# A change to a kernel

A Trainium2 kernel in raw Bass. Each change is traced through the code before it is run; then its result is given, and at the end why.

## The inputs

From the reference program:

~~~python
D_MODEL = 2048
BATCH = 1
SEQ = 256
DEPTH = 2
N_META = 16
N_A = DEPTH // 2
N_B = DEPTH - N_A
HG_KDIM = 128
HG_HEADS = D_MODEL // HG_KDIM
HG_FDIM = HG_HEADS * HG_KDIM
HG_VDIM = D_MODEL // HG_HEADS
CHUNK = 64
FOX_HEADS = 16
FOX_HDIM = D_MODEL // FOX_HEADS
Q_BLOCK = 128
EPS = 1e-6
MASK_VALUE = -1e30
DEPTH_2 = 1
HYENA_WIDTH = 1024
HYENA_ORDER = 2
HYENA_EMB = 33
HYENA_FILTER_HIDDEN = 64
HYENA_FAST_DECAY = 0.3
HYENA_SLOW_DECAY = 1.5
HYENA_TARGET = 1e-2
MLSTM_WIDTH = 1024
MLSTM_HEADS = 4
MLSTM_HEAD_DIM = MLSTM_WIDTH // MLSTM_HEADS
MLSTM_CHUNK = 128
N_MLSTM_GATES = 4 * MLSTM_HEADS
SHORT_CONV = 3
SHORT_CONV_CH = 3 * HYENA_WIDTH + 2 * MLSTM_WIDTH
IN_COLS = SHORT_CONV_CH + 2 * MLSTM_WIDTH + N_MLSTM_GATES + 2 * D_MODEL
FFN_HIDDEN = -(-8 * D_MODEL // (3 * 256)) * 256
RMS_EPS = 1e-6
_drawn_inputs = setup_inputs
def setup_inputs(seed=0):
    out = dict(first_inputs(seed))
    for name, value in second_inputs(seed + 1).items():
        if name != "x":
            out[name + "_2"] = value
    return out
def setup_inputs(seed=0):
    import zlib
    import numpy as np
    out = dict(_drawn_inputs(seed))
    spreads = {}
    factors = {'gamma_lb': 6.844,
     'a_norm': 3.129,
     'a_out_norm': 4.174,
     'kv_norm': 8.0,
     'fox_b_f': 4.451,
     'fox_k_norm': 8.0,
     'b_norm': 8.0,
     'b_q_norm': 8.0,
     'filt_freq1_2': 30.072,
     'filt_freq2_2': 30.968,
     'norm1_w_2': 8.0,
     'w_in_2': 3.483,
     'conv_w_2': 3.466,
     'conv_b_2': 64.0,
     'filt_w1_2': 3.624,
     'filt_b1_2': 4.386,
     'filt_w2_2': 3.616,
     'filt_b2_2': 8.0,
     'filt_w3_2': 3.584,
     'hyena_bias_2': 5.976,
     'mlstm_gate_bias_2': 64.0,
     'w_branch_a_2': 3.52,
     'w_branch_b_2': 64.0,
     'w_out_2': 3.473,
     'norm2_w_2': 64.0,
     'w_gate_up_2': 33.992,
     'w_down_2': 34.008}
    for name, (base, spread) in spreads.items():
        noise = np.random.default_rng([zlib.crc32(name.encode()), seed]).standard_normal(out[name].shape)
        drawn = base * np.exp(spread * noise) if base else spread * noise
        out[name] = jnp.asarray(drawn.astype(out[name].dtype))
    for name, factor in factors.items():
        out[name] = (out[name] * factor).astype(out[name].dtype)
    return out
~~~

## The kernel

This version passes the check below. Parts that the changes do not touch are left out, as marked.

~~~python
from contextlib import ExitStack
import numpy as np
import concourse.bass as bass
from concourse import mybir
F32 = mybir.dt.float32
F32R = mybir.dt.float32r
U32 = mybir.dt.uint32
ALU = mybir.AluOpType
ACT = mybir.ActivationFunctionType
X = mybir.AxisListType.X
P = 128
D = 2048
NT = D // P
META, SEQ = 16, 256
T = META + SEQ
HEADS = 16
HW = 1024
HT = HW // P
MH = 4
FFN = 5632
FT = FFN // P
# ... lines 22 to 25 left out
RING = 4
CHUNK = 1024
GROUP = 4
# ... lines 29 to 39 left out
TWO_PI_C = float(np.float32(2 * np.pi - TWO_PI_A - TWO_PI_B))
ROUND = 1.5 * 2 ** 23
PI_BELOW = 3.1415925
# ... lines 43 to 53 stand in the diff
        return self.c0 + gg * self.k_chunks + c
    def slot(self, gg, c):
        return self.first(gg, c) % RING
    def index(self, p, gg, c):
        return p * (2 * self.k_chunks) + self.first(gg, c)
    def landings(self, p, gg, c):
        return p * (2 * self.k_chunks // RING) + (self.first(gg, c) // RING + 1)
class Mini:
    def __init__(self, tok0, tokens):
        self.c0, self.tok0, self.tokens = Product.chunks, tok0, tokens
        self.use0 = list(Product.uses)
# ... lines 65 to 85 stand in the diff
    n_chunks = Product.chunks
    assert n_chunks % RING == 0 and tuple(stream.shape) == (n_chunks, P, CHUNK)
    pieces = {"a_in": 4, "a_out": 4, "kv": 4, "b_in": 4, "b_out": HEADS, "w2": 4, "branches": 4, "out2": 4,
# ... lines 89 to 91 left out
    for name, n in pieces.items():
        piece0[name], total = total, total + n
        x_split[name] = total
    with ExitStack() as ctx:
        sems = {}
        def S(name):
            if name not in sems:
                sems[name] = ctx.enter_context(nc.semaphore(name))
            return sems[name]
        def sb(stack, name, shape, dt=F32):
            return stack.enter_context(nc.sbuf_tensor(name, shape, dt))
        raw = [sb(ctx, f"raw{i}", [P, CHUNK]) for i in range(RING)]
        hi = [sb(ctx, f"hi{i}", [P, CHUNK], F32R) for i in range(RING)]
        lo = [sb(ctx, f"lo{i}", [P, CHUNK], F32R) for i in range(RING)]
# ... lines 106 to 108 left out
        small = sb(ctx, "small", [P, 2, T])
# ... lines 110 to 114 left out
        PS = ctx.enter_context(nc.psum_tensor("PS", [P, 8, 512], F32))
# ... lines 116 to 134 left out
        with ExitStack() as ph:
            y_win = sb(ph, "y_win", [P, 2, 2, 512])
            y_FB = sb(ph, "y_FB", [P, 2, 2, 512])
            y_SUM = sb(ph, "y_SUM", [P, 2, 512])
            y_K = sb(ph, "y_K", [P, 2, 2, 512])
            y_U = sb(ph, "y_U", [P, 2, 512])
# ... lines 141 to 148 stand in the diff
            AV = sb(ph, "AV", [P, NT, T])
            AZ = sb(ph, "AZ", [P, NT, T])
            AB = sb(ph, "AB", [P, NT, T])
            a_m = sb(ph, "a_m", [P, 2, T])
            gam = sb(ph, "gam", [P, 7, NT])
# ... lines 154 to 158 left out
        with ExitStack() as ph:
            BK = sb(ph, "BK", [P, NT, T])
            BV = sb(ph, "BV", [P, NT, T])
            BQ = sb(ph, "BQ", [P, NT, SEQ])
            BZ = sb(ph, "BZ", [P, NT, SEQ])
# ... lines 164 to 180 left out
        with ExitStack() as ph:
            MG = sb(ph, "MG", [P, 2 * NT, SEQ])
            HY = sb(ph, "HY", [P, 3 * HT, SEQ])
            MO = sb(ph, "MO", [P, HT, SEQ])
            with ExitStack() as sub:
                MV = sb(sub, "MV", [P, HT, SEQ])
                QK = sb(sub, "QK", [P, 2 * HT, SEQ])
                ml_m = sb(sub, "ml_m", [P, 2, 2, SEQ])
                dftm = sb(sub, "dftm", [P, 4, 2, SEQ])
                m_C = sb(sub, "m_C", [P, 16])
            with ExitStack() as sub:
                w3_0 = sb(sub, "w3_0", [FILT, 4, 512])
# ... lines 193 to 203 stand in the diff
        for name in ("a_in", "a_out", "kv", "b_in", "w2", "out2", "gate_up"):
            prod[name].x_ready = piece0[name]
        prod["br_b"].x_ready = piece0["branches"]
        prod["br_a"].x_ready = piece0["branches"] + 2
        prod["b_in"].full_rms = True
        sums_after = [prod["a_in"], prod["kv"], prod["w2"], prod["gate_up"], prod["down"]]
# ... lines 210 to 212 left out
        hi_ready, lo_ready, chunk_used = S("hi_ready"), S("lo_ready"), S("chunk_used")
        bank_free = [S("bank_free0"), S("bank_free1")]
        def group_done(eng, q, p, gg):
# ... lines 216 to 221 stand in the diff
                    if then is before and c in early:
                        early[c]()
# ... lines 224 to 244 stand in the diff
            def weights(slot, chunk_at):
                sp.dma_start(raw[slot][:, :].unsqueeze(1), stream.rearrange("c p n -> p c n")[:, chunk_at, :])\
                    .then_inc(landed[slot], 16)
# ... lines 248 to 258 left out
            for q in range(4):
                sp.wait_ge(S("result_ready"), q + 1)
                sp.dma_start(out[:, 4 * q:4 * q + 4, :], H[:, 4 * q:4 * q + 4, META:]).then_inc(S("stored"), 16)
            sp.wait_ge(S("stored"), 64)
        @block.gpsimd
        def _(gp):
# ... lines 265 to 268 left out
            def fold_squares(i, scratch, n):
                for half in range(2):
                    gp.wait_ge(S("squares"), 4 * i + 2 * half + 2)
# ... lines 272 to 276 left out
                gp.tensor_tensor(t, t, scratch[:, 8:12, 0:n], ALU.add).then_inc(S("squares_adding"), 1)
                gp.wait_ge(S("squares_adding"), 3 * i + 3)
                t = scratch[:, 0:2, 0:n]
                gp.tensor_tensor(t, t, scratch[:, 2:4, 0:n], ALU.add).then_inc(S("squares_folded"), 1)
# ... lines 281 to 304 left out
        def _(act):
# ... lines 306 to 312 left out
            def chunk(q, p, gg, c):
# ... lines 314 to 316 left out
                act.activation(hi[s][:, :], raw[s][:, :], ACT.Copy).then_inc(hi_ready, 1)
            def mini(m):
                for c in range(2):
                    k = m.c0 + c
                    act.wait_ge(landed[k % RING], 16 * (k // RING + 1))
                    act.wait_ge(chunk_used, k + 1)
# ... lines 323 to 331 stand in the diff
            def squares(q, scratch, tok0, n):
                act.activation(scratch[:, 4 * q:4 * q + 4, 0:n], H[:, 4 * q:4 * q + 4, tok0:tok0 + n],
                               ACT.Square).then_inc(S("squares"), 1)
            def scaled_input(name, i, scratch, tok0, n):
                act.wait_ge(chunk_used, prod[name].c0 + RING)
                for q in range(4):
                    act.wait_ge(S("xg_ready"), 16 * i[0] + 4 * q + 4)
                    act.activation(XH[:, 4 * q:4 * q + 4, 0:n], scratch[:, 4 * q:4 * q + 4, 0:n], ACT.Copy)\
# ... lines 340 to 352 left out
            def a_piece(k):
                def do():
                    act.wait_ge(S("xg_ready"), 4 * k + 4)
                    act.activation(XH[:, 4 * k:4 * k + 4, :], AB[:, 4 * k:4 * k + 4, :], ACT.Copy).then_inc(S("xh_ready"), 1)
# ... lines 357 to 373 left out
            def with_log(after, quarter):
                def both(p, gg):
                    after(p, gg)
                    if gg == 0:
                        act.wait_ge(S("a_forget"), 4 * quarter + 4)
                        act.activation(AB[:, 4 * quarter:4 * quarter + 4, :], AF[:, 4 * quarter:4 * quarter + 4, :],
                                       ACT.Ln).then_inc(S("a_log"), 1)
                return both
            tail = follow(act, q, chunk, lambda: None,
                          [(2, fs[0]), (2, fs[1])] + [(1, with_log(fs[2 + i // 2], i)) for i in range(4)], a_mid,
                          early=a_early)
# ... lines 385 to 391 left out
            def a_mix():
# ... lines 393 to 396 left out
                for i in range(HEADS + 2):
                    if i + 1 < HEADS:
                        a_exps(i + 1)
                    if i < HEADS:
# ... lines 401 to 404 left out
                        act.activation(a_VT[s][:, 0:256], PS[:, s, 128:384], ACT.Copy).then_inc(S("a_v"), 1)
                        act.activation(a_VT[s][0:16, 256:384], PS[0:16, s, 0:128], ACT.Copy).then_inc(S("a_v"), 1)
                    if i >= 2:
# ... lines 408 to 412 left out
                        act.activation(AQ[:, h, :], PS[:, 7, 0:T], ACT.Copy).then_inc(S("a_oe"), 1)
# ... lines 414 to 416 left out
                for g in range(4):
                    act.wait_ge(S("a_gated"), g + 1)
                    act.activation(XH[:, 4 * g:4 * g + 4, :], AQ[:, 4 * g:4 * g + 4, :], ACT.Copy)\
                        .then_inc(S("xh_ready"), 1)
            follow(act, prod["a_out"], chunk, a_mix, [(2, nothing)])
            follow(act, prod["kv"], chunk, lambda: scaled_input("kv", (1, 1), AB, 0, T), [(4, nothing)],
                   lambda: rms(1, T))
            mini(prod["fl"])
            def b_mid():
                act.wait_ge(S("f_abs"), 1)
                own(act.activation(F_row[:, 2, :], F_row[:, 1, :], ACT.Exp, scale=-1.0))
# ... lines 428 to 434 stand in the diff
                    if h >= 2:
                        act.wait_ge(S("b_sum"), h - 1)
                    act.activation(b_SQ[h % 2][:, 0:T], BK[:, h, :], ACT.Square).then_inc(S("b_sq"), 1)
                    act.activation(b_SQ[h % 2][:, T:T + SEQ], BQ[:, h, :], ACT.Square).then_inc(S("b_sq"), 1)
# ... lines 439 to 443 left out
                for i in range(HEADS + 2):
                    if i < HEADS:
# ... lines 446 to 449 left out
                        act.activation(b_VT[s][:, 0:256], PS[:, 4, 128:384], ACT.Copy).then_inc(S("b_v"), 1)
                        act.activation(b_VT[s][0:16, 256:384], PS[0:16, 4, 0:128], ACT.Copy).then_inc(S("b_v"), 1)
# ... lines 452 to 456 left out
                    if 1 <= i <= HEADS:
# ... lines 458 to 461 left out
                        act.activation(b_PT[h % 2][:, 0:256], PS[:, 6, 0:256], ACT.Copy).then_inc(S("b_pta"), 1)
                    if i >= 2:
                        h = i - 2
                        act.wait_ge(S("b_y"), h + 1)
# ... lines 466 to 477 stand in the diff
                act.wait_ge(S("m_gates_scaled"), 1)
                for d in range(2):
                    for k in range(2):
                        r = 32 * (2 * d + k)
                        act.activation(MR[:, d, k, :], small[r:r + MH, 0, 0:SEQ], ACT.Identity,
# ... lines 483 to 493 left out
                act.activation(m_C[:, :], PS[:, 2, 0:16], ACT.Copy).then_inc(S("m_c"), 1)
# ... lines 495 to 511 left out
                def turned(u):
                    act.wait_ge(S("y_ut"), u + 1)
                    act.activation(y_U[:, :, :], PS[:, 2:4, :], ACT.Copy).then_inc(S("y_u"), 1)
# ... lines 515 to 525 left out
                    turned(u)
                for k in range(4):
                    src = (MO if k < 2 else HY)[:, 4 * (k % 2):4 * (k % 2) + 4, :]
# ... lines 529 to 561 stand in the diff
        def _(dve):
            n_self = [0]
            def own(ins, name=None, count=None):
                if name is None:
# ... lines 566 to 574 left out
            def chunk(q, p, gg, c):
# ... lines 576 to 580 left out
            def mini(m):
                for c in range(2):
# ... lines 583 to 585 left out
                    dve.tensor_tensor(lo[k % RING][:, :], raw[k % RING][:, :], hi[k % RING][:, :].bitcast(F32),
                                      ALU.subtract).then_inc(lo_ready, 1)
            def nothing(p, gg):
# ... lines 589 to 600 stand in the diff
                        .then_inc(S("xg_ready"), 1)
            def residual(q, gain, scratch, tok0, n):
# ... lines 603 to 608 stand in the diff
                        gained(2 * p + gg, gain, scratch, tok0, n)
                return after
            def scaled_input(name, gain, scratch, tok0, n, missing):
                for k in range(4 - missing, 3):
                    gained(k, gain, scratch, tok0, n)
# ... lines 614 to 618 left out
            def lo_piece(name, k, src, n):
                dve.wait_ge(S("xh_ready"), piece0[name] + k + 1)
                dve.tensor_tensor(XL[:, 4 * k:4 * k + 4, 0:n], src, XH[:, 4 * k:4 * k + 4, 0:n].bitcast(F32),
                                  ALU.subtract).then_inc(S("xl_ready"), 1)
# ... lines 623 to 644 left out
            def a_piece(k):
                def do():
                    dve.wait_ge(S(f"h_landed{k}"), 16)
                    gained(k, "a_norm", AB, 0, T)
                    lo_piece("a_in", k, AB[:, 4 * k:4 * k + 4, :], T)
# ... lines 650 to 652 left out
            def a_mid():
# ... lines 654 to 657 left out
                dve.tensor_tensor(gam[:, 1, :], g0, gam[:, 0, :], ALU.subtract).then_inc(S("gam_diff"), 1)
                dve.tensor_tensor(gam[:, 2, :], g1, gam[:, 0, :], ALU.subtract).then_inc(S("gam_diff"), 1)
# ... lines 660 to 664 left out
            def forget(quarter):
                hs = range(4 * quarter, 4 * quarter + 4)
                evacuate = scaled(q, AV, 4) if quarter < 2 else scaled(q, AZ, 6)
                def after(p, gg):
                    evacuate(p, gg)
                    if gg == 0:
                        if quarter == 0:
                            dve.wait_ge(S("masks_a_landed"), 16)
                        dve.wait_ge(S("a_act"), 8)
                        for h in hs:
                            dve.tensor_scalar(AF[:, h, :], AF[:, h, :], gam[:, 6, h:h + 1], gam[:, 5, h:h + 1],
                                              ALU.mult, ALU.add).then_inc(S("a_forget"), 1)
                        dve.wait_ge(S("a_log"), quarter + 1)
                        dve.tensor_scalar(AF[:, 4 * quarter:4 * quarter + 4, :], AF[:, 4 * quarter:4 * quarter + 4, :],
                                          -1.0, 1.0, ALU.mult, ALU.add).then_inc(S("a_keys"), 1)
                        for h in hs:
                            dve.tensor_tensor_scan(AB[:, h, :], a_m[:, 1, :], AB[:, h, :], 0.0, ALU.mult, ALU.add)\
                                .then_inc(S("a_summed"), 1)
                return after
            tail = follow(dve, q, chunk, lambda: None, [(2, scaled(q, AQ, 0)), (2, scaled(q, AF, 2))]
                          + [(1, forget(i)) for i in range(4)], a_mid,
                          early=a_early)
            def a_diffs(h):
# ... lines 688 to 690 left out
                chunks = AB[:, h, META:].rearrange("p (c t) -> p c t", c=4)
                middle = AB[:, h, META + 31::64].unsqueeze(2).to_broadcast([P, 4, 64])
                last = AB[:, h, META + 63::64].unsqueeze(2).to_broadcast([P, 4, 64])
                dve.tensor_tensor(w[:, 0, META:].rearrange("p (c t) -> p c t", c=4), chunks, middle, ALU.subtract)\
                    .then_inc(S("a_diff"), 1)
                dve.tensor_copy(w[:, 0, 0:META], AB[:, h, 0:META]).then_inc(S("a_diff"), 1)
                dve.tensor_tensor(w[:, 2, META:].rearrange("p (c t) -> p c t", c=4), last, chunks, ALU.subtract)\
                    .then_inc(S("a_diff"), 1)
                dve.tensor_tensor(w[:, 2, 0:META], AB[:, h, META - 1:META].to_broadcast([P, META]), AB[:, h, 0:META],
                                  ALU.subtract).then_inc(S("a_diff"), 1)
# ... lines 701 to 705 left out
            def a_mix():
# ... lines 707 to 754 left out
                for g in range(5):
                    if g < 4:
# ... lines 757 to 762 left out
                        dst = AQ[:, 4 * g:4 * g + 4, :]
                        dve.tensor_tensor(dst, dst, AZ[:, 4 * g:4 * g + 4, :], ALU.mult).then_inc(S("a_gated"), 1)
                    if g >= 1:
                        k = g - 1
                        dve.wait_ge(S("xh_ready"), piece0["a_out"] + g)
                        dve.tensor_tensor(XL[:, 4 * k:4 * k + 4, :], AQ[:, 4 * k:4 * k + 4, :],
                                          XH[:, 4 * k:4 * k + 4, :].bitcast(F32), ALU.subtract).then_inc(S("xl_ready"), 1)
# ... lines 770 to 781 left out
            def b_input():
# ... lines 783 to 785 left out
                dve.sem_inc(bank_free[0], 1)
# ... lines 787 to 793 left out
            def b_mid():
# ... lines 795 to 805 left out
            def b_logits(h):
# ... lines 807 to 812 left out
                for i, (a, b) in enumerate(((0, 144), (144, 416))):
                    dve.scalar_tensor_tensor(out=b_L[s][:, a:b], in0=PS[:, 2 + s, a:b],
                                             scalar=b_FQ[:, HEADS * i + h:HEADS * i + h + 1],
                                             in1=fox_m[:, a:b], op0=ALU.add, op1=ALU.add).then_inc(S("b_logit"), 1)
# ... lines 817 to 833 left out
            def b_mix():
# ... lines 835 to 843 left out
                dve.wait_ge(S("b_act"), 4)
                b_qk_norm(0)
                for i in range(HEADS + 3):
# ... lines 847 to 859 left out
                    if 2 <= i <= HEADS + 1:
                        h = i - 2
                        dve.wait_ge(S("b_o"), h + 1)
                        dve.tensor_tensor(b_Y[h % 3][:, :], PS[:, 7, 0:SEQ], BZ[:, h, :], ALU.mult).then_inc(S("b_y"), 1)
                    if i >= 3:
                        h = i - 3
                        dve.wait_ge(S("xh_ready"), piece0["b_out"] + h + 1)
                        dve.tensor_tensor(XL[:, h, 0:SEQ], b_Y[h % 3][:, :], XH[:, h, 0:SEQ].bitcast(F32),
                                          ALU.subtract).then_inc(S("xl_ready"), 1)
            tail_b = follow(dve, prod["b_out"], chunk, b_mix, [(2, residual(prod["b_out"], "norm1", MG, META, SEQ))])
            q = prod["w2"]
# ... lines 871 to 881 stand in the diff
                        return rest[:, j, a:b]
                    def col(name, j, k=0):
                        return par[:, bass.ds(p * 8 + (4 * gg + j + COLS[name] + 40 * k), 1)]
                    steps = p * 24 + 12 * gg
                    for j in range(GROUP):
                        dve.tensor_scalar(dst(j, 0, SEQ), src(j, 0, SEQ), col("conv_w", j, 1), col("conv_b", j),
                                          ALU.mult, ALU.add).then_inc(S("conv_step"), 1)
                    dve.wait_ge(S("conv_step"), steps + 4)
                    for j in range(GROUP):
                        dve.scalar_tensor_tensor(out=dst(j, 1, SEQ), in0=src(j, 0, SEQ - 1), scalar=col("conv_w", j, 0),
                                                 in1=dst(j, 1, SEQ), op0=ALU.mult, op1=ALU.add)\
                            .then_inc(S("conv_step"), 1)
                    dve.wait_ge(S("conv_step"), steps + 8)
                    for j in range(GROUP):
                        dve.scalar_tensor_tensor(out=dst(j, 0, SEQ - 1), in0=src(j, 1, SEQ), scalar=col("conv_w", j, 2),
                                                 in1=dst(j, 0, SEQ - 1), op0=ALU.mult, op1=ALU.add)\
                            .then_inc(S("conv_step"), 1)
                    dve.wait_ge(S("conv_step"), steps + 12)
# ... lines 900 to 903 left out
            tail_w2 = follow(dve, q, chunk, w2_input,
# ... lines 905 to 907 left out
            def mlstm():
# ... lines 909 to 911 left out
                dve.sem_inc(bank_free[0], 1)
# ... lines 913 to 930 left out
                for n in range(2 * MH + 1):
                    if n < 2 * MH:
# ... lines 933 to 936 left out
                        dve.tensor_tensor(m_NM[s][:, :, :], PS[:, 2 + s, 0:SEQ].unsqueeze(1).to_broadcast([P, 2, SEQ]),
                                          ml_m[:, d, :, :], ALU.add).then_inc(S("m_arg"), 1)
# ... lines 939 to 956 left out
                for h in range(MH):
# ... lines 958 to 965 left out
                    if h == 0:
                        dve.wait_ge(S("m_o"), 2)
                    dve.tensor_tensor(y, y, fw, ALU.mult).then_inc(S("m_out"), 1)
            def hyena():
# ... lines 970 to 1004 left out
                def gated(u):
                    half, o = u // 2, u % 2
# ... lines 1007 to 1019 left out
                for u in range(4):
# ... lines 1021 to 1023 left out
                    if u == 3:
                        for k in range(2):
                            lo_piece("branches", k, MO[:, 4 * k:4 * k + 4, :], SEQ)
                    gated(u)
            def mixers():
                mlstm()
                hyena()
                for k in (2, 3):
# ... lines 1032 to 1049 stand in the diff
                lo_piece("out2", k, MG[:, 4 * k:4 * k + 4, :], SEQ)
            tail_b = follow(dve, prod["br_b"], chunk, mixers, [(2, branch(prod["br_b"], False))], at=3,
                            early={2: tail_w2})
            tail2 = follow(dve, prod["br_a"], chunk, tail_b, [(2, branch(prod["br_a"], True))])
            def split_mixed():
                tail2()
                for k in (2, 3):
                    mixed_piece(k)
            tail_o = follow(dve, prod["out2"], chunk, split_mixed, [(2, residual(prod["out2"], "norm2", g_scratch, META, SEQ))])
            q = prod["gate_up"]
            def ffn_input():
                tail_o()
# ... lines 1062 to 1079 stand in the diff
            rms(4, SEQ)
            dve.wait_ge(S("xg_ready"), 6 * 16)
            for k in range(4):
                dve.tensor_tensor(H[:, 4 * k:4 * k + 4, META:], f_xg[:, 4 * k:4 * k + 4, :], rs, ALU.mult)\
# ... lines 1084 to 1094 stand in the diff
                        for c in range(q.k_chunks):
                            s = q.slot(gg, c)
                            pe.wait_ge(lo_ready, q.index(p, gg, c) + (RING + 1))
                            for kk in range(2):
                                k = 2 * c + kk
                                x = q.x_tile + k
                                if first and gg == 0 and k % pieces[2] == 0:
# ... lines 1102 to 1110 stand in the diff
                if pieces is None:
                    pieces = ("xl_ready", q.x_ready, 4)
                pair(0, True)
                with pe.Fori(1, q.pairs) as p:
                    pair(p, False)
            def mini(m):
                pe.wait_ge(bank_free[0], m.use0[0] + 1)
                for c in range(2):
                    s = (m.c0 + c) % RING
                    pe.wait_ge(lo_ready, m.c0 + c + RING + 1)
# ... lines 1121 to 1128 stand in the diff
                    pe.wait_ge(bank_free[1], sums_after[i].use0[1] + 1)
                else:
                    pe.wait_ge(bank_free[0], sums_after[i].use0[0] + 3)
                tiles_left = 2 if i < 4 else NT
                for k in range(tiles_left):
                    if i < 4 and k == 0:
                        pe.wait_ge(S("squares_folded"), i + 1)
                    elif i == 4 and k % 4 == 0:
                        pe.wait_ge(S("squares"), 4 * i + k // 4 + 1)
# ... lines 1138 to 1143 left out
            pe.sem_inc(bank_free[0], 1)
            pe.sem_inc(bank_free[1], 1)
# ... lines 1146 to 1212 left out
            for gg in range(2):
                pe.wait_ge(bank_free[gg], prod["a_out"].use0[gg] + 1)
# ... lines 1215 to 1235 left out
            for gg in range(2):
                pe.wait_ge(bank_free[gg], prod["b_out"].use0[gg] + 1)
# ... lines 1238 to 1312 left out
            for gg in range(2):
                pe.wait_ge(bank_free[gg], prod["br_b"].use0[gg] + (1 if gg else 0))
# ... lines 1315 to 1328 left out
            pe.wait_ge(S("m_qk"), 4)
            pe.wait_ge(bank_free[0], prod["br_b"].use0[0] + 1)
# ... lines 1331 to 1440 left out
                    y_turn(u + 1)
            product(prod["br_b"], between={3: lambda: pe.wait_ge(S("y_out"), 4)})
# ... lines 1443 to 1449 stand in the diff
    return w.reshape(k // 256, 2, P, n // 512, 512).transpose(3, 0, 2, 1, 4).reshape(-1, P, CHUNK)
def mini_tiles(w, places):
    wide = np.zeros((D, P), w.dtype)
# ... lines 1453 to 1533 left out
~~~

## The check

Each version is built for the chip and then run in the instruction-level simulator with its race detector on. The run must end, and the outputs must be finite and agree with the reference within bounds. A version can fail by a data race, a semaphore race, a deadlock, NaN or inf, wrong values, a read of memory that it has not written, or a refusal by the build. The simulator fills memory that was never written with NaN and refuses most reads of bytes that still belong to an earlier tile.

## Change 1, to the kernel above

~~~diff
--- before.py
+++ after.py
@@ -43,11 +43,19 @@
 class Product:
     chunks = 0
     uses = [0, 0]
-    def __init__(self, pairs, k_chunks, tok0, tokens, x_tile=0):
+    halves = 0
+    sums = 0
+    def __init__(self, pairs, k_chunks, tok0, tokens, x_tile=0, residual=False, scaled=True):
         self.c0, self.pairs, self.k_chunks = Product.chunks, pairs, k_chunks
         self.tok0, self.tokens, self.x_tile = tok0, tokens, x_tile
         self.use0 = list(Product.uses)
         self.full_rms = False
+        self.two = 2 * tokens <= 512
+        self.half0, self.sum0 = Product.halves, Product.sums
+        if self.two:
+            Product.sums += 2 * pairs if scaled else 0
+            if not residual:
+                Product.halves += 2 * pairs
         Product.chunks += 2 * pairs * k_chunks
         Product.uses = [u + pairs for u in Product.uses]
     def first(self, gg, c):
@@ -65,21 +73,21 @@
         Product.chunks += 2
         Product.uses = [Product.uses[0] + 1, Product.uses[1]]
 def layout():
-    Product.chunks, Product.uses = 0, [0, 0]
+    Product.chunks, Product.uses, Product.halves, Product.sums = 0, [0, 0], 0, 0
     p = {}
     p["a_in"] = Product(8, 8, 0, T)
     p["a_out"] = Product(2, 8, 0, T)
     p["kv"] = Product(4, 8, 0, T)
     p["fl"] = Mini(0, T)
     p["b_in"] = Product(4, 8, META, SEQ)
-    p["b_out"] = Product(2, 8, 0, SEQ)
+    p["b_out"] = Product(2, 8, 0, SEQ, residual=True)
     p["w2"] = Product(11, 8, 0, SEQ)
     p["gates"] = Mini(0, SEQ)
-    p["br_b"] = Product(2, 4, 0, SEQ)
-    p["br_a"] = Product(2, 4, 0, SEQ, x_tile=HT)
-    p["out2"] = Product(2, 8, 0, SEQ)
+    p["br_b"] = Product(2, 4, 0, SEQ, scaled=False)
+    p["br_a"] = Product(2, 4, 0, SEQ, x_tile=HT, scaled=False)
+    p["out2"] = Product(2, 8, 0, SEQ, residual=True)
     p["gate_up"] = Product(11, 8, 0, SEQ)
-    p["down"] = Product(2, 22, 0, SEQ)
+    p["down"] = Product(2, 22, 0, SEQ, residual=True)
     return p
 def program(nc, stream, h_in, params, consts, masks_a, mask_fox, mask_ml, dft, windows, z_pos, w1, w2, w3, out):
     prod = layout()
@@ -141,8 +149,8 @@
         with ExitStack() as ph:
             f_xg = sb(ph, "f_xg", [P, NT, SEQ])
             f_sq = sb(ph, "f_sq", [P, NT, SEQ])
-        XH = sb(ctx, "XH", [P, NT, T], F32R)
-        XL = sb(ctx, "XL", [P, NT, T], F32R)
+        XX = sb(ctx, "XX", [P, NT, 2, T], F32R)
+        XH, XL = XX[:, :, 0, :], XX[:, :, 1, :]
         with ExitStack() as ph:
             AQ = sb(ph, "AQ", [P, NT, T])
             AF = sb(ph, "AF", [P, NT, T])
@@ -193,11 +201,13 @@
                 y_T = [sb(sub, f"y_T{s}", [P, 2, 512]) for s in range(2)]
                 w3_1 = sb(sub, "w3_1", [FILT, 4, 512])
             w3_t = (w3_0, w3_1)
+            with ExitStack() as sub:
+                br_t = [sb(sub, f"br_t{s}", [P, GROUP, SEQ]) for s in range(2)]
         with ExitStack() as ph:
             with ExitStack() as sub:
                 g_scratch = sb(sub, "g_scratch", [P, NT, SEQ])
-            GH = sb(ph, "GH", [P, FT, SEQ], F32R)
-            GL = sb(ph, "GL", [P, FT, SEQ], F32R)
+            GG = sb(ph, "GG", [P, FT, 2, SEQ], F32R)
+            GH, GL = GG[:, :, 0, :], GG[:, :, 1, :]
             g_s = sb(ph, "g_s", [P, GROUP, SEQ])
             g_p = sb(ph, "g_p", [P, GROUP, SEQ])
         block = ctx.enter_context(nc.Block())
@@ -216,6 +226,8 @@
             eng.wait_ge(chunk_used, q.index(p, gg, q.k_chunks - 1) + (RING + 1))
         def bank_group(gg, n):
             return PS[:, 4 * gg:4 * gg + GROUP, 0:n]
+        def bank_halves(gg):
+            return PS[:, 4 * gg:4 * gg + GROUP, SEQ:2 * SEQ]
         def follow(eng, q, chunk, before, parts, mid=lambda: None, at=2, early={}):
             def group(p, gg, then):
                 for c in range(q.k_chunks):
@@ -224,21 +236,31 @@
                     chunk(q, p, gg, c)
                     if c == (at if then is before else 2):
                         then()
+                    if c == min(5, q.k_chunks - 1) and then is not before:
+                        late[0]()
+                        late[0] = nothing_late
+            def nothing_late():
+                pass
+            late = [nothing_late]
+            def do(after, p, gg):
+                late[0] = after(p, gg) or nothing_late
+            def both(after, p, gg):
+                (after(p, gg) or nothing_late)()
             then, p0 = before, 0
             for pairs, after in parts:
                 group(p0, 0, then)
                 if p0 == 0:
                     mid()
-                group(p0, 1, lambda: after(p0, 0))
+                group(p0, 1, lambda: do(after, p0, 0))
                 if pairs == 2:
-                    group(p0 + 1, 0, lambda: after(p0, 1))
-                    group(p0 + 1, 1, lambda: after(p0 + 1, 0))
+                    group(p0 + 1, 0, lambda: do(after, p0, 1))
+                    group(p0 + 1, 1, lambda: do(after, p0 + 1, 0))
                 elif pairs > 2:
                     with eng.Fori(p0 + 1, p0 + pairs) as p:
-                        group(p, 0, lambda: after(p - 1, 1))
-                        group(p, 1, lambda: after(p, 0))
+                        group(p, 0, lambda: do(after, p - 1, 1))
+                        group(p, 1, lambda: do(after, p, 0))
                 p0 += pairs
-                then = (lambda last, do: lambda: do(last, 1))(p0 - 1, after)
+                then = (lambda last, of: lambda: both(of, last, 1))(p0 - 1, after)
             return then
         @block.sync
         def _(sp):
@@ -323,9 +345,26 @@
                     act.activation(hi[k % RING][:, :], raw[k % RING][:, :], ACT.Copy).then_inc(hi_ready, 1)
             def through(q, dst, p_first, func, name):
                 def after(p, gg):
-                    act.wait_ge(bank_free[gg], p + (q.use0[gg] + 2))
-                    t = dst[:, bass.ds((p - p_first) * 8 + 4 * gg, 4), 0:q.tokens]
-                    act.activation(t, t, func).then_inc(S(name), 1)
+                    def tiles():
+                        return dst[:, bass.ds((p - p_first) * 8 + 4 * gg, 4), 0:q.tokens]
+                    def activate():
+                        if q.two:
+                            act.wait_ge(S("sum_scaled"), 2 * p + (q.sum0 + gg + 1))
+                        else:
+                            act.wait_ge(bank_free[gg], p + (q.use0[gg] + 2))
+                        t = dst[:, bass.ds(p * 8 + (4 * gg - 8 * p_first), 4), 0:q.tokens]
+                        act.activation(t, t, func).then_inc(S(name), 1)
+                    if not q.two:
+                        return activate()
+                    half(q, p, gg, tiles)
+                    return activate
+                return after
+            def half(q, p, gg, dst):
+                group_done(act, q, p, gg)
+                act.activation(dst(), bank_halves(gg), ACT.Copy).then_inc(S("half_copied"), 1)
+            def halves(q, dst, p_first):
+                def after(p, gg):
+                    half(q, p, gg, lambda: dst[:, bass.ds((p - p_first) * 8 + 4 * gg, 4), 0:q.tokens])
                 return after
             def nothing(p, gg):
                 pass
@@ -428,7 +467,7 @@
                 act.activation(F_row[:, 3, :], F_row[:, 2, :], ACT.Ln, bias=ones[0:HEADS, 0:1]).then_inc(S("f_ln"), 1)
             q = prod["b_in"]
             tail_b = follow(act, q, chunk, lambda: scaled_input("b_in", (2, None), BN, META, SEQ),
-                            [(2, nothing), (2, through(q, BZ, 2, ACT.Silu, "b_act"))], b_mid, at=1)
+                            [(2, halves(q, BQ, 0)), (2, through(q, BZ, 2, ACT.Silu, "b_act"))], b_mid, at=1)
             def b_mix():
                 tail_b()
                 for h in range(HEADS):
@@ -466,12 +505,18 @@
                         act.activation(XH[:, h, 0:SEQ], b_Y[h % 3][:, :], ACT.Copy).then_inc(S("xh_ready"), 1)
             follow(act, prod["b_out"], chunk, b_mix, [(2, nothing)])
             q = prod["w2"]
+            def conv_half(p, gg):
+                act.wait_ge(S("conv_step"), p * 24 + 12 * gg)
+                half(q, p, gg, lambda: MG[:, 2 * NT - GROUP:2 * NT, :])
             def silu_qk(p, gg):
-                act.wait_ge(S("conv_step"), p * 24 + (12 * gg + 12))
-                dst = QK[:, bass.ds((p - 3) * 8 + 4 * gg, 4), :]
-                act.activation(dst, dst, ACT.Silu).then_inc(S("m_qk"), 1)
+                conv_half(p, gg)
+                def activate():
+                    act.wait_ge(S("conv_step"), p * 24 + (12 * gg + 12))
+                    dst = QK[:, bass.ds((p - 3) * 8 + 4 * gg, 4), :]
+                    act.activation(dst, dst, ACT.Silu).then_inc(S("m_qk"), 1)
+                return activate
             tail_w2 = follow(act, q, chunk, lambda: scaled_input("w2", (3, 2), MG, META, SEQ),
-                             [(3, nothing), (2, silu_qk), (1, nothing), (1, through(q, MO, 6, ACT.Sigmoid, "m_o")),
+                             [(3, conv_half), (2, silu_qk), (1, halves(q, MV, 5)), (1, through(q, MO, 6, ACT.Sigmoid, "m_o")),
                               (4, through(q, MG, 7, ACT.Sigmoid, "merge_gates"))], lambda: rms(2, SEQ))
             mini(prod["gates"])
             def mixers():
@@ -529,33 +574,57 @@
                     if k == 2:
                         act.wait_ge(S("y_out"), 4)
                     act.activation(XH[:, 4 * k:4 * k + 4, 0:SEQ], src, ACT.Copy).then_inc(S("xh_ready"), 1)
-            follow(act, prod["br_b"], chunk, mixers, [(2, nothing)], at=3, early={2: tail_w2})
+            def branch_half(q):
+                def after(p, gg):
+                    act.wait_ge(S("branch_taken"), q.half0 - prod["br_b"].half0 + 2 * p + gg - 1)
+                    half(q, p, gg, lambda: br_t[gg][:, :, :])
+                return after
+            def first_branch_half(q):
+                def after(p, gg):
+                    if p == 0:
+                        half(q, p, gg, lambda: br_t[gg][:, :, :])
+                    else:
+                        branch_half(q)(p, gg)
+                return after
+            tail_br = follow(act, prod["br_b"], chunk, mixers, [(2, first_branch_half(prod["br_b"]))], at=3,
+                             early={2: tail_w2})
             def mixed_piece(k):
                 act.wait_ge(S("mixed"), k + 1)
                 act.wait_ge(chunk_used, prod["br_a" if k < 2 else "out2"].c0 + RING)
                 act.activation(XH[:, 4 * k:4 * k + 4, 0:SEQ], MG[:, 4 * k:4 * k + 4, :], ACT.Copy)\
                     .then_inc(S("xh_ready"), 1)
             def mixed_group(p, gg):
+                branch_half(prod["br_a"])(p, gg)
                 if p == 0:
                     mixed_piece(gg)
-            follow(act, prod["br_a"], chunk, lambda: None, [(2, mixed_group)])
+            tail_br = follow(act, prod["br_a"], chunk, tail_br, [(2, mixed_group)])
             def split_mixed():
+                tail_br()
                 for k in (2, 3):
                     mixed_piece(k)
             follow(act, prod["out2"], chunk, split_mixed, [(2, nothing)])
             q = prod["gate_up"]
             def gate_up(p, gg):
                 if gg == 0:
-                    act.wait_ge(bank_free[0], p + (q.use0[0] + 2))
-                    act.activation(g_s[:, :, :], g_s[:, :, :], ACT.Silu).then_inc(S("g_silu"), 1)
+                    act.wait_ge(S("g_prod"), p)
+                    half(q, p, 0, lambda: g_s[:, :, :])
+                    def activate():
+                        act.wait_ge(S("sum_scaled"), 2 * p + (q.sum0 + 1))
+                        act.activation(g_s[:, :, :], g_s[:, :, :], ACT.Silu).then_inc(S("g_silu"), 1)
                 else:
-                    act.wait_ge(S("g_prod"), p + 1)
-                    act.activation(GH[:, bass.ds(p * 4, 4), :], g_p[:, :, :], ACT.Copy).then_inc(S("gh_ready"), 1)
+                    act.wait_ge(S("gl_ready"), p)
+                    half(q, p, 1, lambda: g_p[:, :, :])
+                    def activate():
+                        act.wait_ge(S("g_prod"), p + 1)
+                        act.activation(GH[:, bass.ds(p * 4, 4), :], g_p[:, :, :], ACT.Copy).then_inc(S("gh_ready"), 1)
+                return activate
             tail_gu = follow(act, q, chunk, lambda: scaled_input("gate_up", (4, 3), g_scratch, META, SEQ),
                              [(11, gate_up)], lambda: rms(3, SEQ))
             def final_squares(p, gg):
-                act.wait_ge(bank_free[gg], p + (prod["down"].use0[gg] + 2))
-                squares(2 * p + gg, f_sq, META, SEQ)
+                def square():
+                    act.wait_ge(bank_free[gg], p + (prod["down"].use0[gg] + 2))
+                    squares(2 * p + gg, f_sq, META, SEQ)
+                return square
             follow(act, prod["down"], chunk, tail_gu, [(2, final_squares)])()
             rms(4, SEQ)
         @block.vector
@@ -589,12 +658,23 @@
                 pass
             def scaled(q, dst, p_first):
                 def after(p, gg):
-                    group_done(dve, q, p, gg)
-                    rs = small[:, 1, T - q.tokens:T] if q.full_rms else small[:, 1, 0:q.tokens]
-                    dve.tensor_tensor(dst[:, bass.ds((p - p_first) * 8 + 4 * gg, 4), 0:q.tokens],
-                                      bank_group(gg, q.tokens), rs.unsqueeze(1).to_broadcast([P, GROUP, q.tokens]),
-                                      ALU.mult).then_inc(bank_free[gg], 1)
+                    def tiles():
+                        return dst[:, bass.ds((p - p_first) * 8 + 4 * gg, 4), 0:q.tokens]
+                    rs = (small[:, 1, T - q.tokens:T] if q.full_rms else small[:, 1, 0:q.tokens])\
+                        .unsqueeze(1).to_broadcast([P, GROUP, q.tokens])
+                    if q.two:
+                        both_halves(q, p, gg, tiles)
+                        t = tiles()
+                        dve.tensor_tensor(t, t, rs, ALU.mult).then_inc(S("sum_scaled"), 1)
+                    else:
+                        group_done(dve, q, p, gg)
+                        dve.tensor_tensor(tiles(), bank_group(gg, q.tokens), rs, ALU.mult).then_inc(bank_free[gg], 1)
                 return after
+            def both_halves(q, p, gg, dst):
+                dve.wait_ge(S("half_copied"), 2 * p + (q.half0 + gg + 1))
+                t = dst()
+                dve.tensor_tensor(t, t, bank_group(gg, q.tokens), ALU.add).then_inc(bank_free[gg], 1)
+                dve.wait_ge(bank_free[gg], p + (q.use0[gg] + 2))
             def gained(k, gain, scratch, tok0, n):
                 for t in range(4 * k, 4 * k + 4):
                     dve.tensor_scalar(scratch[:, t, 0:n], H[:, t, tok0:tok0 + n], pc(gain, t), None, ALU.mult)\
@@ -603,6 +683,9 @@
                 def after(p, gg):
                     group_done(dve, q, p, gg)
                     dst = H[:, p * 8 + 4 * gg:p * 8 + 4 * gg + 4, T - q.tokens:T]
+                    if q.two:
+                        dve.tensor_tensor(dst, dst, bank_halves(gg), ALU.add).then_inc(S("sum_scaled"), 1)
+                        dve.wait_ge(S("sum_scaled"), q.sum0 + 2 * p + gg + 1)
                     dve.tensor_tensor(dst, dst, bank_group(gg, q.tokens), ALU.add).then_inc(bank_free[gg], 1)
                     dve.wait_ge(bank_free[gg], p + (q.use0[gg] + 2))
                     if (p, gg) != (1, 1):
@@ -871,11 +954,10 @@
             def conv(dst_tiles, tile0):
                 rest = MG[:, 2 * NT - GROUP:2 * NT, :]
                 def after(p, gg):
-                    group_done(dve, q, p, gg)
-                    dve.tensor_tensor(rest, bank_group(gg, SEQ),
-                                      small[:, 1, 0:SEQ].unsqueeze(1).to_broadcast([P, GROUP, SEQ]), ALU.mult)\
-                        .then_inc(bank_free[gg], 1)
-                    dve.wait_ge(bank_free[gg], p + (q.use0[gg] + 2))
+                    both_halves(q, p, gg, lambda: rest)
+                    dve.tensor_tensor(rest, rest, small[:, 1, 0:SEQ].unsqueeze(1).to_broadcast([P, GROUP, SEQ]),
+                                      ALU.mult).then_inc(S("sum_scaled"), 1)
+                    dve.wait_ge(S("sum_scaled"), 2 * p + (q.sum0 + gg + 1))
                     def dst(j, a, b):
                         return dst_tiles[:, bass.ds(p * 8 + (4 * gg + j - tile0), 1), a:b].rearrange("p o t -> p (o t)")
                     def src(j, a, b):
@@ -1032,18 +1114,20 @@
                     lo_piece("branches", k, HY[:, 4 * (k - 2):4 * (k - 2) + 4, :], SEQ)
             def branch(q, second):
                 def after(p, gg):
-                    group_done(dve, q, p, gg)
                     a = MG[:, bass.ds(p * 8 + 4 * gg, 4), :]
                     b = MG[:, bass.ds(p * 8 + (4 * gg + NT), 4), :]
+                    t = br_t[gg][:, :, :]
+                    both_halves(q, p, gg, lambda: t)
+                    n = q.half0 - prod["br_b"].half0 + 2 * p + gg + 1
                     if second:
-                        dve.tensor_tensor(a, a, bank_group(gg, SEQ), ALU.mult).then_inc(bank_free[gg], 1)
-                        dve.wait_ge(bank_free[gg], p + (q.use0[gg] + 2))
+                        dve.tensor_tensor(a, a, t, ALU.mult).then_inc(S("branch_taken"), 1)
+                        dve.wait_ge(S("branch_taken"), n)
                         dve.tensor_tensor(a, a, b, ALU.add).then_inc(S("mixed"), 1)
                         if p == 0:
-                            mixed_piece(gg)
+                            return lambda: mixed_piece(gg)
                     else:
                         dve.wait_ge(S("merge_gates"), 8)
-                        dve.tensor_tensor(b, b, bank_group(gg, SEQ), ALU.mult).then_inc(bank_free[gg], 1)
+                        dve.tensor_tensor(b, b, t, ALU.mult).then_inc(S("branch_taken"), 1)
                 return after
             def mixed_piece(k):
                 dve.wait_ge(chunk_used, prod["br_a" if k < 2 else "out2"].c0 + RING)
@@ -1062,18 +1146,19 @@
                 scaled_input("gate_up", "norm2", g_scratch, META, SEQ, 1)
             rs = small[:, 1, 0:SEQ].unsqueeze(1).to_broadcast([P, GROUP, SEQ])
             def gate_up(p, gg):
-                group_done(dve, q, p, gg)
-                if gg == 0:
-                    dve.tensor_tensor(g_s[:, :, :], bank_group(0, SEQ), rs, ALU.mult).then_inc(bank_free[0], 1)
-                else:
-                    dve.tensor_tensor(g_p[:, :, :], bank_group(1, SEQ), rs, ALU.mult).then_inc(bank_free[1], 1)
-                    dve.wait_ge(bank_free[1], p + (q.use0[1] + 2))
+                t = (g_s, g_p)[gg][:, :, :]
+                both_halves(q, p, gg, lambda: t)
+                dve.tensor_tensor(t, t, rs, ALU.mult).then_inc(S("sum_scaled"), 1)
+                if gg == 1:
+                    dve.wait_ge(S("sum_scaled"), 2 * p + (q.sum0 + 2))
                     dve.wait_ge(S("g_silu"), p + 1)
                     dve.tensor_tensor(g_p[:, :, :], g_s[:, :, :], g_p[:, :, :], ALU.mult).then_inc(S("g_prod"), 1)
-                    dve.wait_ge(S("gh_ready"), p + 1)
-                    dve.tensor_tensor(GL[:, bass.ds(p * 4, 4), :], g_p[:, :, :],
-                                      GH[:, bass.ds(p * 4, 4), :].bitcast(F32), ALU.subtract).then_inc(S("gl_ready"), 1)
-                    dve.wait_ge(S("gl_ready"), p + 1)
+                    def low():
+                        dve.wait_ge(S("gh_ready"), p + 1)
+                        dve.tensor_tensor(GL[:, bass.ds(p * 4, 4), :], g_p[:, :, :],
+                                          GH[:, bass.ds(p * 4, 4), :].bitcast(F32), ALU.subtract)\
+                            .then_inc(S("gl_ready"), 1)
+                    return low
             tail_gu = follow(dve, q, chunk, ffn_input, [(11, gate_up)], lambda: rms(3, SEQ))
             follow(dve, prod["down"], chunk, tail_gu, [(2, residual(prod["down"], "norm_f", f_xg, META, SEQ))])()
             gained(3, "norm_f", f_xg, META, SEQ)
@@ -1084,11 +1169,14 @@
                     .then_inc(S("result_ready"), 1)
         @block.tensor
         def _(pe):
-            def passes(bank, n, w_hi, w_lo, x_hi, x_lo, start, stop):
-                pe.matmul(PS[:, bank, 0:n], w_hi, x_hi, start=start, stop=False)
-                pe.matmul(PS[:, bank, 0:n], w_hi, x_lo, start=False, stop=False)
-                return pe.matmul(PS[:, bank, 0:n], w_lo, x_hi, start=False, stop=stop)
-            def product(q, xh=XH, xl=XL, between={}, pieces=None):
+            def passes(bank, n, w_hi, w_lo, x, start, stop):
+                pe.matmul(PS[:, bank, 0:n], w_hi, x[:, 0], start=start, stop=False)
+                pe.matmul(PS[:, bank, 0:n], w_hi, x[:, 1], start=False, stop=False)
+                return pe.matmul(PS[:, bank, 0:n], w_lo, x[:, 0], start=False, stop=stop)
+            def passes_two(bank, n, w_hi, w_lo, x, start, stop):
+                pe.matmul(PS[:, bank, 0:2 * n], w_hi, x, start=start, stop=stop, skip_group_check=True)
+                return pe.matmul(PS[:, bank, 0:n], w_lo, x[:, 0], start=False, stop=stop, skip_group_check=True)
+            def product(q, xx=XX, between={}, pieces=None):
                 def pair(p, first):
                     for gg in range(2):
                         pe.wait_ge(bank_free[gg], p + (q.use0[gg] + 1))
@@ -1102,9 +1190,9 @@
                                     pe.wait_ge(S(pieces[0]), pieces[1] + k // pieces[2] + 1)
                                 for j in range(GROUP):
                                     col = slice(512 * kk + 128 * j, 512 * kk + 128 * j + 128)
-                                    ins = passes(4 * gg + j, q.tokens, hi[s][:, col], lo[s][:, col],
-                                                 xh[:, x, 0:q.tokens], xl[:, x, 0:q.tokens],
-                                                 k == 0, k == 2 * q.k_chunks - 1)
+                                    ins = (passes_two if q.two else passes)(
+                                        4 * gg + j, q.tokens, hi[s][:, col], lo[s][:, col],
+                                        xx[:, x, :, 0:q.tokens], k == 0, k == 2 * q.k_chunks - 1)
                             ins.then_inc(chunk_used, 1)
                             if first and gg == 0 and c in between:
                                 between[c]()
@@ -1121,8 +1209,8 @@
                     for kk in range(8):
                         k = 8 * c + kk
                         col = slice(128 * kk, 128 * kk + 128)
-                        ins = passes(0, m.tokens, hi[s][:, col], lo[s][:, col], XH[:, k, 0:m.tokens],
-                                     XL[:, k, 0:m.tokens], k == 0, k == NT - 1)
+                        ins = passes(0, m.tokens, hi[s][:, col], lo[s][:, col], XX[:, k, :, 0:m.tokens],
+                                     k == 0, k == NT - 1)
                     ins.then_inc(chunk_used, 1)
             def squares_sum(i, scratch, n):
                 if i < 4:
@@ -1443,7 +1531,7 @@
             product(prod["br_a"])
             product(prod["out2"])
             product(prod["gate_up"], between={5: lambda: squares_sum(3, g_scratch, SEQ)})
-            product(prod["down"], GH, GL, pieces=("gl_ready", 0, 4))
+            product(prod["down"], GG, pieces=("gl_ready", 0, 4))
             squares_sum(4, f_sq, SEQ)
 def tiles(w):
     k, n = w.shape
~~~

### Trace

1. Hunks in order.
 - `Product`: new counters `halves` and `sums`, flag `two`, bases `half0` and `sum0`.
 - `layout`: flags for residual and branch products.
 - `XH`/`XL` become views of `XX [P,NT,2,T]`; `GH`/`GL` become views of `GG`; `br_t` is a new sub-scope.
 - `follow` gains a `late` closure, run at c = min(5, k_chunks-1).
 - ACT: `half` copies PSUM columns 256:512 to SBUF. `through`, `halves`, `conv_half`, `branch_half`, `gate_up` and `final_squares` change.
 - DVE: `both_halves`, `scaled`, `residual`, `conv`, `branch`, `gate_up`.
 - PE: `passes_two` and interleaved operands.

2. Matmul. T=272 gives 544 > 512, so a_in, a_out and kv keep `passes`; tokens 256 gives exactly 512, one bank. At k=0 the first matmul of `passes_two` has start and writes columns 0:512, setting their bits; the second, start False, adds w_lo·x_hi to 0:256. Columns 256:512 collect w_hi·x_lo. The low pass writes only columns already written. By the Trainium skill's PSUM page, start clears the whole bank; only this group lives in bank 4·gg+j. The moving operand `xx[:, x, :, 0:256]` has partition step one row, then [2][256]: 512 columns, legal. Mini takes `x[:,0]` and `x[:,1]` with n = 272 or 256, as before. The sum of halves is the same three products.

3. Counter bases. half0: b_in 0 (8 groups), w2 8 (22), br_b 30, br_a 34, gate_up 38; b_out, out2 and down add none, and ACT copies none there. sum0: b_in 0, b_out 8, w2 12, out2 34, gate_up 38, down 60. Checks: w2 p=0 gg=0 waits half_copied >= 9, the first copy after b_in's 8. w2 p=10 gg=1 waits sum_scaled >= 20+12+2 = 34, its 22nd increment after 12. down p=0 gg=0 waits 61. Each counter is incremented by one engine in order, so no wait can be met by a foreign increment.

4. PSUM collision? ACT reads 256:512 and DVE reads 0:256 of the same banks. ACT first does `group_done`; DVE waits `half_copied`, incremented by that copy; DVE's add frees the bank. PE waits bank_free. The two reads are serialized. In `residual` DVE alone reads both halves, with `sum_scaled` between the two in-place adds to H.

5. `follow` order. Group (0,0) has `then is before`, so late is not run. Group (0,1) sets late at c=2 and runs it at c=5. The tail uses `both`, which runs both parts at once. With k_chunks=4 late falls at c=3. In a Fori body setting and running occur in the same group, so p is the right expression. b_in p=3 gg=1: ACT copies, then waits sum_scaled >= 8; DVE needs only the copy. No cycle.

6. gate_up cycle? ACT (p,0): g_prod >= p, copy to g_s; late waits sum_scaled 2p+39. DVE (p,0): add and scale at c=2. At (p,1), one group later, DVE waits g_silu p+1, issued by ACT at c=5 of the earlier group. ACT (p,1) waits gl_ready >= p; DVE's `low` for p-1 ran at c=5 of group (p,0). ACT's late waits g_prod p+1, produced at DVE's c=2; DVE's `low` then waits gh_ready. Chunk 5 needs only chunk 1 consumed and banks freed at c=2. For p=0 the waits are zero; for p=10 the tail orders copy, product, GH, GL. The removed `gl_ready` wait guarded g_p against DVE's next write; ACT's copy now waits it, and DVE follows through half_copied.

7. conv. `conv_half` waits 12(2p+gg): all earlier groups' steps, so `rest` is free. p=4 gg=1 waits 108 and its silu 120. Merge-gate group p=10 gg=1 writes MG tiles 28:32, the same bytes as `rest`; ACT had waited conv_step 120 before that. DVE's scaling is followed by a wait of 2p+sum0+gg+1.

8. Branches. br_b (1,0) waits branch_taken >= 1, its slot's earlier user (0,0); (1,1) waits 2. br_a (0,0) waits 3, which is br_b (1,0). The negative value at p=0 is avoided by `first_branch_half`. ACT's `mixed_piece` waits `mixed`, incremented by DVE at c=2 after the copy; DVE's piece is late at c=3, and chunk 3's hi comes after ACT's piece. No cycle.

9. bank_free now rises before the scaling. Does a reader use it as "data ready"? `through` moved to sum_scaled; the tail's wait of 8 covers all of BQ and BZ. MV is scaled at p=5, and DVE later increments bank_free for p=6 to 10 from the same strict FIFO queue. `conv` and `gate_up` were moved too.

10. Addresses. If the allocator stacks scopes, y_win (0..8192), y_FB (..16384), y_SUM (..20480), y_K (..28672), y_U (..32768) lie under XX. Interleaving moves bytes: XH tiles 0:8 spanned 0..8704 and now span 0..16320; XL tiles 0:8 spanned 17408..26112 and now end at 17408. ACT writes XH pieces 0 and 1 after `turned`, without waiting y_out. So is y_FB still read then? The old write already covered y_win and the first 512 bytes of y_FB, so under that placement its first part had to be dead there; the new write covers the rest. The y_FB reads are in lines left out, so this cannot be fully closed. DVE's XL pieces are at u == 3, where the old ones already covered most of y_SUM and y_K. Pieces 2 and 3 wait y_out 4 on ACT and come after hyena on DVE, clearing y_K and y_U.

11. GG over g_scratch: GL now overlaps it too, but is written after gate_up's rms, hence after the PE squares sum. br_t takes the start of a sub-scope where MV and w3_0 lay; ACT's first write follows br_b's matmuls, later on PE than their users. f_xg and f_sq come after gate_up's last XX read. Total space grows nowhere visible.

12. Operands: `bank_halves` is [P,4,256], fp32, PSUM read by ACT, legal. `both_halves` has one PSUM input. The views take dynamic slices as `stream.rearrange(...)` already does. `q` in the closures is rebound only after the tails that need it.

13. Weighing: no printed line fails. The riskiest new access is ACT's XH piece 1 over y_FB, only supported by the old 512-byte overlap; the riskiest shared access with a closing line is the PSUM half read, closed by `dve.wait_ge(S("half_copied"), ...)`. A pass is forecast, with a data race over y_FB as the remaining alternative.

Verdict before the run: it passes the check (chance of passing: 76 in 100).

### Result

The version passed the check. It also gave the right result on a Trainium2 chip.

## Why change 1 passed

A near version deadlocked:

~~~text
DeadlockException: Deadlock detected!
simulate(): machine quiescent with 49 timeline(s) still parked — deadlock:
  core 0 I-14023: parked on SemWait { wait: SyncWait { sync_type: semaphore, id: 105, ant_name: Some("lo_ready"), wait_mode: sem_ge_imm, wait_value: Some(548), wait_reg: None }, receive_overhead_ns: 29 }
  core 0 I-140
~~~

From that version to this one:

~~~diff
--- before.py
+++ after.py
@@ -46,5 +46,5 @@
     halves = 0
     sums = 0
-    def __init__(self, pairs, k_chunks, tok0, tokens, x_tile=0, residual=False):
+    def __init__(self, pairs, k_chunks, tok0, tokens, x_tile=0, residual=False, scaled=True):
         self.c0, self.pairs, self.k_chunks = Product.chunks, pairs, k_chunks
         self.tok0, self.tokens, self.x_tile = tok0, tokens, x_tile
@@ -54,5 +54,5 @@
         self.half0, self.sum0 = Product.halves, Product.sums
         if self.two:
-            Product.sums += 2 * pairs
+            Product.sums += 2 * pairs if scaled else 0
             if not residual:
                 Product.halves += 2 * pairs
@@ -84,6 +84,6 @@
     p["w2"] = Product(11, 8, 0, SEQ)
     p["gates"] = Mini(0, SEQ)
-    p["br_b"] = Product(2, 4, 0, SEQ)
-    p["br_a"] = Product(2, 4, 0, SEQ, x_tile=HT)
+    p["br_b"] = Product(2, 4, 0, SEQ, scaled=False)
+    p["br_a"] = Product(2, 4, 0, SEQ, x_tile=HT, scaled=False)
     p["out2"] = Product(2, 8, 0, SEQ, residual=True)
     p["gate_up"] = Product(11, 8, 0, SEQ)
@@ -353,5 +353,5 @@
                         else:
                             act.wait_ge(bank_free[gg], p + (q.use0[gg] + 2))
-                        t = tiles()
+                        t = dst[:, bass.ds(p * 8 + (4 * gg - 8 * p_first), 4), 0:q.tokens]
                         act.activation(t, t, func).then_inc(S(name), 1)
                     if not q.two:
~~~

The easiest thing to break is a wait whose base comes from counting increments. `residual` waits `S("sum_scaled")` for `q.sum0 + 2 * p + gg + 1`, so `sum0` must equal the increments really issued. `branch` increments `branch_taken` and `mixed`, never `sum_scaled`. `Product.sums += 2 * pairs if scaled else 0`, with `scaled=False` on `br_b` and `br_a`, leaves `out2` at base 34: 8 from `b_in`, 4 from `b_out`, 22 from `w2`. Its first wait is 35, met by its own first add.

The near version counted 4 for each branch product, giving base 42. Its first `out2` wait is 43, but only 35 increments exist.

The message fits. `out2` starts at chunk 532, and the tensor engine waits for `lo_ready` at index + 5, so 548 is chunk 543: group (0,1), c = 3. The vector engine runs `residual` for group (0,0) after c = 2 of that group, so the low part of chunk 543 is never made. The printed part of the message names only `lo_ready`; the `sum_scaled` wait behind it follows from the printed lines, 43 asked against 35 issued. The other differing line, `t = dst[:, bass.ds(p * 8 + (4 * gg - 8 * p_first), 4), 0:q.tokens]`, gives the same offset as `tiles()` and changes no count. The rule comes from the code: a base may count only increments that are issued.

The trace in hindsight. Step 3 decided it: it recounts `sum0` per product (`w2` 12, `out2` 34) and so closes the risk on which the near version hung.

Step 10 is false in "the first 512 bytes of y_FB". The write is `XH[:, 4 * k:4 * k + 4, 0:SEQ]`, so under its assumed placement the old end is 7·1088 + 1024 = 8640, which is 448 bytes past 8192. "the new write covers the rest" is also false: it is strided and ends at 16256. Step 13 repeats the false figure in "the old 512-byte overlap".

Step 10 rested on left-out `y_FB` reads and a guessed placement; step 9 rested on left-out `MV` readers. The simulator pass shows no `y_FB` race reported, and the chip result was right.

To carry over. When a change gives several products a shared semaphore with a running base, count for each product the increments its own code path issues, and compare that with what the base adds, especially for products that skip the incrementing step.
